# A change to a kernel

A Trainium2 kernel in raw Bass. Each change is traced through the code before it is run; then its result is given, and at the end why.

## The inputs

From the reference program:

~~~python
D_MODEL = 1024
BATCH = 1
SEQ = 512
DEPTH = 2
N_MIXERS = 2
N_HEADS = 16
HEAD_DIM = 64
ATTN_WIDTH = N_HEADS * HEAD_DIM
A_KV_HEADS = 2
A_WINDOW = 128
B_KV_HEADS = 2
CMP_BLOCK = 32
CMP_STRIDE = 16
CMP_HIDDEN = 256
SEL_BLOCK = 64
SEL_TOPK = 16
SEL_LOCAL = 2
B_WINDOW = 512
REL_BUCKETS = 32
REL_MAX_DIST = 1024
D_FF = -(-(8 * D_MODEL) // (3 * 256)) * 256
BLOCK_Q = 128
SEL_QCHUNK = 64
RMS_EPS = 1e-6
NEG_INF = -1e30
FORCE_SCORE = 1e6
N_A_LAYERS = (DEPTH + 1) // 2
N_B_LAYERS = DEPTH // 2
A_QKV_WIDTH = ATTN_WIDTH + 2 * A_KV_HEADS * HEAD_DIM
B_IN_WIDTH = ATTN_WIDTH + 6 * B_KV_HEADS * HEAD_DIM + 3 * N_HEADS
CHUNK = 64
LN_EPS = 1e-5
GMLP_HEADS = 4
GMLP_WIDTH = D_MODEL
GMLP_HEAD_DIM = GMLP_WIDTH // GMLP_HEADS
GMLP_BLOCK = 128
POOL_WINDOWS = (2, 4, 8, 16)
POOL_GROUPS = len(POOL_WINDOWS)
POOL_WIDTH = D_MODEL
POOL_GROUP_DIM = POOL_WIDTH // POOL_GROUPS
EVEN_IN = 3 * GMLP_WIDTH + 2 * POOL_WIDTH
EVEN_MIX = GMLP_WIDTH + POOL_WIDTH
MLA_HEADS = 16
def setup_inputs(seed=0):
    out = dict(first_inputs(seed))
    for name, value in second_inputs(seed + 1).items():
        if name != "x":
            out[name + "_2"] = value
    return out
def setup_inputs(seed=0):
    import zlib
    import numpy as np
    out = dict(_drawn_inputs(seed))
    spreads = {}
    factors = {'attn_norm': 4.768,
     'a_b_qkv': 5.39,
     'a_sinks': 8.0,
     'b_cmp_pos': 4.253,
     'ada_b_2': 8.0,
     'gmlp_norm_g_2': 8.0,
     'gmlp_norm_b_2': 8.0,
     'gmlp_bs_2': 8.0,
     'pool_b_2': 8.0,
     'pool_scale_2': 4.446,
     'mla_q_norm_g_2': 8.0,
     'mla_kv_norm_g_2': 8.0}
    for name, (base, spread) in spreads.items():
        noise = np.random.default_rng([zlib.crc32(name.encode()), seed]).standard_normal(out[name].shape)
        drawn = base * np.exp(spread * noise) if base else spread * noise
        out[name] = jnp.asarray(drawn.astype(out[name].dtype))
    for name, factor in factors.items():
        out[name] = (out[name] * factor).astype(out[name].dtype)
    return out
~~~

## The kernel

This version passes the check below. Parts that the changes do not touch are left out, as marked.

~~~python
from contextlib import ExitStack
import numpy as np
import concourse.bass as bass
from concourse import mybir
F32 = mybir.dt.float32
F32R = mybir.dt.float32r
I32 = mybir.dt.int32
ALU = mybir.AluOpType
ACT = mybir.ActivationFunctionType
AX_X = mybir.AxisListType.X
P = 128
SEQ, D = 512, 1024
DC = D // P
# ... lines 14 to 17 left out
DFF = 2816
FC = DFF // P
MIX = 2048
MC = MIX // P
TILES = 8
UNIT = TILES * P
RING = 4
# ... lines 25 to 34 left out
A_K, A_V, A_Q, A_O = 0, 1, 2, 10
FFN0 = 18
B_KC, B_VC, B_KS, B_VS, B_G, B_W1, B_Q, B_O = (FFN0 + 66 + n for n in (0, 1, 2, 4, 6, 7, 15, 23))
FFN1 = B_O + 8
E_V = FFN1 + 66
E_X = E_V + 8
E_U = E_X + 20
E_O = E_U + 16
O_C = E_O + 16
O_H = O_C + 4
O_O = O_H + 33
UNITS = O_O + 16
# ... lines 47 to 63 left out
MID_A, MID_FFN, MID_B, MID_E, MID_O = 2, (10, 40), 32, 62, 78
XK_A, XK_FFN, XK_B, XK_E, XK_O = 0, (8, 38), 30, 60, 76
# ... lines 66 to 69 left out
PIECES, PIECE = 4, 768
# ... lines 71 to 75 left out
def build(nc, xT, weights, cols, rows, rel, onehot, w2, posc, ada, ws, bs, pcnt, pos, out):
    ctx = ExitStack()
    with ctx:
# ... lines 79 to 86 left out
        mid = sb("mid", [P, FC, SEQ])
        xk = sb("xk", [P, 2, 2, SEQ], F32R)
# ... lines 89 to 111 left out
        qT = mid[:, 8:16, :]
        tb = [mid[:, 16 + 2 * b:18 + 2 * b, :] for b in range(2)]
        vtok = mid[:, 20:22, :]
# ... lines 115 to 122 left out
        qB = mid[:, 0:8, :]
        b_s = [mid[:, 8 + 2 * b:10 + 2 * b, :] for b in range(2)]
        b_pt = [mid[:, 12 + 2 * b:14 + 2 * b, :] for b in range(2)]
        kk = gen[0:HD, 0:2048].rearrange("p (r g t) -> p r g t", r=2, g=KV)
        ks = xk
        b_vf = [gen[:, 2048 + 512 * r:2560 + 512 * r] for r in range(2)]
        gelt = gen[:, 3072:3584].rearrange("p (v n) -> p v n", v=2)
        gfeat = mid[:, 12, :]
# ... lines 131 to 134 left out
        b_pc = [gen[:, at:at + 256].rearrange("p (e q) -> p e q", e=2) for at in (5568, 4608)]
# ... lines 136 to 142 left out
        xg = mid[:, 8:12, :].rearrange("p a t -> p (a t)")[:, 0:1984].rearrange("p (v m n) -> p v m n", v=2, m=16)
        xgs = gsp[:, 0:3968].rearrange("p (s v n) -> p s v n", s=2, v=2)
        c_s = [mid[:, 13, 256 * b:256 * b + 256].rearrange("p (e n c) -> p e n c", e=2, n=NB) for b in range(2)]
        c_p = [mid[:, 14, 256 * b:256 * b + 256].rearrange("p (e n c) -> p e n c", e=2, n=NB) for b in range(2)]
        gel = mid[:, 15, 0:248].rearrange("p (v k n) -> p v k n", v=2, k=2)
# ... lines 148 to 152 left out
        last = mid[:, 16:22, :].rearrange("p a t -> p (a t)")
# ... lines 154 to 165 left out
        zs = [mid[:, 16 + e, :] for e in range(2)]
        qn = [mid[:, 18 + k, :] for k in range(2)]
        std_kv, rstd_kv = mid[:, 20, :], mid[:, 21, :]
        qcs = gsp[:, 0:2048].rearrange("p (s k t) -> p s k t", s=2, k=2)
        qns = gsp[:, 2048:4096].rearrange("p (e s t) -> p e s t", e=2, s=2)
        ols = xk
# ... lines 172 to 181 left out
        hi_done, w_ready, unit_used = sem("hi_done"), sem("w_ready"), sem("unit_used")
        xs_hi, xs_ready = sem("xs_hi"), sem("xs_ready")
        sq_ready, sq_used, std_ready, rstd_ready = sem("sq_ready"), sem("sq_used"), sem("std_ready"), sem("rstd_ready")
        xk_hi, xk_ready, out_ready, res_ready = sem("xk_hi"), sem("xk_ready"), sem("out_ready"), sem("res_ready")
        mid_ready = sem("mid_ready")
# ... lines 187 to 199 left out
        gate_free, up_free, silu_ready = sem("gate_free"), sem("up_free"), sem("silu_ready")
# ... lines 201 to 220 left out
        u_out, za_silu = sem("u_out"), sem("za_silu")
# ... lines 222 to 239 left out
        def in_steps(eng, steps, ahead, slot):
            for s in range(ahead):
                slot(s, 0, False)
            with eng.Fori(0, PAIRS // 2 - 1) as i:
                for s in range(ahead, ahead + steps):
                    slot(s, i, False)
            for s in range(ahead, ahead + steps):
                slot(s, PAIRS // 2 - 1, True)
        def run_slot(stages, steps, s, i, last):
            for stage, lag in stages:
                m = s - lag
                if m >= steps and not last:
                    stage(m - steps, i + 1)
                elif 0 <= m < steps:
                    stage(m, i)
        block = ctx.enter_context(nc.Block())
        @block.sync
        def _(sp):
# ... lines 258 to 266 left out
            def load_units(first, end):
# ... lines 268 to 270 left out
                with sp.Fori(start // RING, end // RING) as i:
# ... lines 272 to 302 left out
            load_units(2, A_O + RING)
# ... lines 304 to 306 left out
            with sp.Fori(1, PAIRS // 2) as i:
# ... lines 308 to 315 left out
            load_units(A_O + RING, B_O + RING)
            for b in range(2):
                load_b(b, 0)
            with sp.Fori(1, PAIRS // 2) as i:
                for b in range(2):
                    load_b(b, i)
            load_units(B_O + RING, UNITS)
# ... lines 323 to 327 left out
        def _(pool):
# ... lines 329 to 335 left out
            pool.affine_select(out=ident[:, :], in_=ident[:, :], compare_op=ALU.not_equal, fill=1.0, base=0,
# ... lines 337 to 339 left out
            pool.memset(credit[:, 2:3], 0.0).then_inc(up_free, 2)
            pool.memset(credit[:, 3:4], 0.0).then_inc(mid_ready, 2)
# ... lines 342 to 344 left out
            pool.memset(credit[:, 7:8], 0.0).then_inc(u_out, 2)
            pool.memset(credit[:, 8:9], 0.0).then_inc(za_silu, 2)
# ... lines 347 to 350 left out
            def split_lo(slot, unit):
                pool.wait_ge(hi_done, unit + 1)
                pool.tensor_tensor(wsp[:, slot, 1, :], raw[:, slot, :], wsp[:, slot, 0, :].bitcast(F32),
                                   ALU.subtract).then_inc(w_ready, 1)
            with pool.Fori(0, UNITS // RING) as i:
# ... lines 356 to 360 left out
        def _(act):
            def split_hi(u, i=0):
# ... lines 363 to 365 left out
                if u >= RING:
                    act.wait_ge(unit_used, i * RING + (u + 1 - RING))
                act.activation(wsp[:, u % RING, 0, :], raw[:, u % RING, :], ACT.Copy).then_inc(hi_done, 1)
            def scaled_hi(gain, base):
                for j in range(DC):
                    if base:
                        act.wait_ge(res_ready, base - DC + j + 1)
                    else:
                        act.wait_ge(x_in[j // 4], 16)
                    act.activation(xs[:, 0, j, :], hT[:, j, :], ACT.Copy, scale=col(gain, j)).then_inc(xs_hi, 1)
            def squares(n):
                for j in range(DC):
                    if n in NORM_LN:
                        act.wait_ge(ln_cent, 8 * NORM_LN.index(n) + j + 1)
                    elif n == NORM_FINAL:
                        act.wait_ge(res_ready, RES[n] - DC + j + 1)
                    if j >= 4:
                        act.wait_ge(sq_used, 8 * n + (max(j - 4, 1) if n < NORM_FINAL else j - 3))
                    act.activation(tmp[:, j % 4, :], hT[:, j, :], ACT.Square).then_inc(sq_ready, 1)
# ... lines 385 to 396 stand in the diff
                        head(k + 1, i)
                        split_hi(u0 + k + AHEAD, i)
                for k in range(whole * RING, n):
                    if k + 1 < n:
                        head(k + 1)
                    split_hi(u0 + k + AHEAD)
            def ffn(n, u0):
                def silu(p, i):
                    act.wait_ge(gate_free, i * 2 + (2 + FC * n + p + 1))
                    act.activation(tmp[:, 2 + p, :], tmp[:, p, :], ACT.Silu).then_inc(silu_ready, 1)
# ... lines 407 to 413 stand in the diff
                        ada_piece(0, i)
# ... lines 415 to 420 stand in the diff
                        ada_piece(3, i)
# ... lines 422 to 429 stand in the diff
            act.wait_ge(cols_in, 16)
            act.wait_ge(consts, 6)
            split_hi(0)
            scaled_hi("attn0", 0)
            for u in range(1, AHEAD):
                split_hi(u)
            brow = gen[0:HEADS, 2048:2048 + BIAS_COLS]
            act.wait_ge(brow_mm, 4)
            for n in range(4):
                w = BIAS_COLS // 4
                act.activation(brow[:, w * n:w * n + w], bank[1 + n][0:HEADS, 0:w], ACT.Copy).then_inc(brow_copied, 1)
# ... lines 441 to 452 left out
            act.activation(a_ks[0:HD], a_k, ACT.Copy).then_inc(k_hi, 1)
            with act.Fori(0, 2) as i:
                for k in range(RING):
                    split_hi(A_Q + k + AHEAD, i)
            def queries_hi(b, e, loaded):
                act.wait_ge(tq_in[b], loaded)
                act.activation(qs[b][e][0], q_raw[b][e], ACT.Copy).then_inc(qs_hi, 1)
# ... lines 460 to 471 left out
                    queries_hi(0, m - 5, i * TQ_A + 2 * TQ_A)
            def a_turn(m, i):
                b, w = m % 2, (128 if m % 4 == 0 else 256)
                act.wait_ge(a_ptmm, i * 8 + (m + 1))
                act.activation(a_pt[b][:, :, 0:w], bank[2 + b].rearrange("p (e k) -> p e k", e=2)[:, :, 0:w],
                               ACT.Copy).then_inc(a_pt_ready, 1)
            act.wait_ge(unit_used, A_Q + DC)
# ... lines 479 to 484 stand in the diff
            ffn(0, FFN0)
            scaled_hi("attn1", RES[2])
            squares(2)
            for u in range(3, 6):
                split_hi(B_KC + u)
            for v in range(2):
                act.wait_ge(cmp_in, 2 * v + 2)
                act.activation(xgs[:, 0, v, :], xg[:, v].rearrange("p m n -> p (m n)"), ACT.Copy).then_inc(cmp_hi, 1)
# ... lines 493 to 495 left out
            act.activation(ks[0:HD].rearrange("p r g t -> p (r g t)"), kk.rearrange("p r g t -> p (r g t)"), ACT.Copy
# ... lines 497 to 502 left out
            for v in range(2):
                for u in range(11 + 4 * v, 15 + 3 * v):
                    split_hi(B_KC + u)
                act.wait_ge(unit_used, B_W1 + 4 * v + 4)
                act.activation(gelt[0:62, v, :], bank[v][0:62, 0:256], ACT.Gelu_apprx_tanh).then_inc(gelu_ready, 1)
            def keep_q(k, i):
                act.wait_ge(q_free, i * RING + (12 + k + 1))
                act.activation(qB[:, i * RING + k, :], q_new[:, k, :], ACT.Copy).then_inc(q_ready, 1)
# ... lines 511 to 513 left out
            def c_keep(k, i):
                act.wait_ge(c_t, i * RING + (2 + k + 1))
                act.activation(pcT[:, bass.ds(i * 8 + 2 * k, 2), :],
                               bank[6 + k % 2][:, 0:256].rearrange("p (e q) -> p e q", e=2), ACT.Copy).then_inc(c_pt, 1)
            for s in range(DC + 2):
# ... lines 519 to 525 left out
                if s == DC - 1:
                    act.wait_ge(unit_used, B_Q + DC)
# ... lines 528 to 536 left out
                    queries_hi(1, m - 5, i * TQ_B + (4 * TQ_A + TQ_B))
                if m in (13, 14) and not (isinstance(i, int) and i > 0):
                    queries_hi(0, m - 13, i * TQ_B + (4 * TQ_A + 2 * TQ_B))
            def b_turn(m, i):
                b, w = m % 2, P * ((m % 8) // 2 + 1)
                if again(i, m):
                    act.wait_ge(b_pv, i * 16 + (m - 1))
                for r in range(2):
# ... lines 545 to 550 stand in the diff
            ffn(1, FFN1)
            def modulated_hi(l):
                for j in range(DC):
                    act.wait_ge(mod_x, 16 * l + j + 1)
                    act.activation(xs[:, 0, j, :], tmp[:, j % 4, :], ACT.Identity, bias=modg[:, l, 8 + j:9 + j]
                                   ).then_inc(xs_hi, 1)
            def residual_bias(l):
                for j in range(DC):
# ... lines 559 to 575 left out
            for g in range(4):
# ... lines 577 to 581 left out
                for e in range(2):
                    split_hi(u0 + AHEAD + 2 + e)
                    act.wait_ge(unit_used, u0 + 3 + e)
                    if g:
                        act.wait_ge(mid_ready, MID_E + 2 * (g - 1) + e + 1)
                    act.activation(tmp[:, e, :], bank[2 + e][:, :], ACT.Silu).then_inc(zb_silu, 1)
                act.wait_ge(pool_x, g + 1)
                act.activation(pooled[:, 0], wsum[(g + 1) % 2][:, :, 16:], ACT.Copy).then_inc(pool_hi, 1)
                for e in range(2):
                    act.wait_ge(sv_mm, 2 * g + e + 1)
                    act.activation(mid[:, 8 + 2 * g + e, :], bank[6 + e][:, :], ACT.Copy).then_inc(sv_ready, 1)
                split_hi(u0 + AHEAD + 4)
            act.dma_start(posi, pos.partition_broadcast(P)).then_inc(pos_in, 16)
            def za(p, i):
# ... lines 596 to 601 stand in the diff
                    split_hi(E_U + AHEAD + 2 * p + 1, i)
                    za(p, i)
            out_inputs(E_O, MC, MID_E)
            act.wait_ge(trig_arg, 1)
            act.activation(sinb, arg, ACT.Sin, scale=col("sign")).then_inc(trig_ready, 1)
            act.wait_ge(trig_arg, 2)
            act.activation(cosb, turns, ACT.Sin).then_inc(trig_ready, 1)
# ... lines 609 to 612 left out
            def latent_square(n):
                k = LATENT[n]
                act.wait_ge(unit_used, O_C + n + 1)
# ... lines 616 to 625 left out
            for k in range(2):
                act.wait_ge(c_normed, k + 2)
                act.activation(qcs[:, 0, k, :], qn[k], ACT.Copy).then_inc(qc_hi, 1)
            split_hi(O_C + 6)
            split_hi(O_C + 7)
            def nope_hi(hp):
                for e in range(2):
                    act.wait_ge(uq_mm, hp * 3 + (e + 1))
                    act.activation(qns[:, e, 0, :], bank[e][:, :], ACT.Copy).then_inc(n_hi, 1)
            def keep_latent(hp, u):
                act.wait_ge(lat_mm, hp + 1)
                act.activation(ql[0], bank[4][:, :], ACT.Copy).then_inc(ql_ready, 1)
                act.wait_ge(unit_used, u + 1)
                act.activation(ql[1], bank[5][:, :], ACT.Copy).then_inc(ql_ready, 1)
# ... lines 640 to 646 left out
            def o_turn(m, hp):
# ... lines 648 to 651 left out
                act.activation(o_pt[b][:, 0:w], bank[2 + b][:, 0:w], ACT.Copy).then_inc(o_pt_ready, 1)
            def latent_hi(e, hp):
                act.wait_ge(o_pv, hp * 8 + (4 * e + 4))
                act.activation(ols[:, e, 0, :], bank[4 + e][:, :], ACT.Copy).then_inc(ol_hi, 1)
            def pair_of_heads(hp, last):
# ... lines 657 to 667 left out
                for e in range(2):
                    act.wait_ge(unit_used, hp * RING + (u0 + e + 1))
                    act.wait_ge(mid_ready, hp * 2 + (MID_O - 1 + e))
# ... lines 671 to 675 left out
                    keep_latent(hp + 1, hp * RING + (u0 + 3))
            nope_hi(0)
            split_hi(O_C + 8)
            act.wait_ge(kvt_mm, 1)
            act.activation(kvt, bank[6][:, :], ACT.Copy).then_inc(kvt_ready, 1)
            keep_latent(0, O_H + 1)
            with act.Fori(0, PAIRS - 1) as hp:
# ... lines 683 to 688 stand in the diff
                act.wait_ge(ln_scaled, j + 1)
                act.activation(hT[:, j, :], hT[:, j, :], ACT.Identity, scale=col("ln_g1", j), bias=col("ln_b1", j)
                               ).then_inc(ln_done, 1)
        @block.tensor
        def _(pe):
            def mm3(dst, w, x, first, last):
                pe.matmul(dst, w[0], x[0], start=first, stop=False)
# ... lines 696 to 703 left out
            def project(u, dst, i=0, norm=None):
# ... lines 705 to 709 left out
                x.then_inc(unit_used, 1)
# ... lines 711 to 715 left out
                    pe.matmul(bank[7][:, :], mean_w[:, :], rstd[:, :], start=True, stop=True).then_inc(sq_used, 1)
                    return
                for j in range(DC):
                    pe.wait_ge(sq_ready, 8 * n + j + 1)
                    pe.matmul(bank[7][:, :], mean_w[:, :], tmp[:, j % 4, :], start=j == 0, stop=j == DC - 1
                              ).then_inc(sq_used, 1)
            def to_tokens(dst, src):
# ... lines 723 to 733 stand in the diff
                            x.then_inc(out_ready, 1)
                    x.then_inc(unit_used, 1)
                for k in range(2):
                    unit(k)
                whole = (n - 3) // RING
                with pe.Fori(0, whole) as i:
                    for k in range(2, 2 + RING):
                        unit(k, i)
                for k in range(2 + whole * RING, n):
                    unit(k, 0, k == n - 1)
            def ffn(n, u0):
# ... lines 745 to 748 left out
                def pair(p, i):
                    for g, free in enumerate((gate_free, up_free)):
                        pe.wait_ge(free, i * 2 + (FC * n + p + 1))
                        project(u0 + 2 * p + g, bank[2 * (p % 2) + g][:, :], i)
                pair(1, 0)
                last = FC // 2 - 2
                with pe.Fori(0, last) as i:
                    pair(2, i)
                    pair(3, i)
                pe.wait_ge(ada_used, PIECES + 32 * (n + 1))
                for j in range(24):
                    x = pe.matmul(bank[6][:, j:j + 1], ada_acc[:, j * P:j * P + P], one[:, 0:1], start=True, stop=True)
# ... lines 761 to 769 stand in the diff
                pe.matmul(bank[1 + n][0:HEADS, 0:w], gen[0:33, 0:HEADS], gen[0:33, 16 + w * n:16 + w * n + w],
                          start=True, stop=True).then_inc(brow_mm, 1)
            pe.wait_ge(consts, 6)
            project(A_K, bank[0][:, :], norm=0)
            pe.wait_ge(brow_copied, 4)
            project(A_V, bank[1][:, :])
            mean_square(0)
            with pe.Fori(0, 2) as i:
# ... lines 778 to 802 left out
            def a_values(m, i):
# ... lines 804 to 808 left out
                for e in range(2):
                    for kb, at in enumerate(blocks):
                        x = pe.matmul(bank[4 + b][:, e * HD:e * HD + HD], a_pt[b][:, e, kb * P:kb * P + P],
                                      vtok[:, 0, pp * HD + at * P:pp * HD + at * P + HD],
                                      start=kb == 0, stop=kb == len(blocks) - 1)
                x.then_inc(a_pv, 1)
            def a_turn_out(m, i):
                b, blk = m % 2, m % 4
                pe.wait_ge(a_o_ready, i * 8 + (m + 1))
                if blk == 0:
                    pe.wait_ge(mid_ready, i * 2 + (m // 4 + 1))
                pe.transpose(bank[6 + m // 4][:, blk * P:blk * P + P], a_o[b], ident[:, :]).then_inc(a_ot, 1)
            pe.wait_ge(q_ready, DC)
            pe.wait_ge(v_feat, 1)
            to_tokens(bank[1], a_vf).then_inc(v_mm, 1)
            pe.wait_ge(vtok_ready, 1)
# ... lines 825 to 832 stand in the diff
            project(B_VC, bank[1][:, :])
            mean_square(2)
            for r in range(2):
                project(B_KS + r, bank[2 + r][:, :])
            for r in range(2):
                project(B_VS + r, bank[4 + r][:, :])
            project(B_G, bank[6][:, :])
            for v in range(2):
                pe.wait_ge(cmp_in_ready, v + 1)
                for m in range(16):
# ... lines 843 to 847 left out
                    if m % 4 == 3:
                        x.then_inc(unit_used, 1)
# ... lines 850 to 932 left out
            def b_turn_out(m, i):
# ... lines 934 to 937 left out
                if blk == 0:
                    pe.wait_ge(mid_ready, i * 2 + (MID_B + pp))
                pe.transpose(bank[7][:, blk * P:blk * P + P], b_o[blk % 2], ident[:, :]).then_inc(b_ot, 1)
            pe.wait_ge(q_ready, 2 * DC)
            pe.wait_ge(k_ready, 2)
            def b_slot(s, i, last):
                if s == 2:
                    c_turn(RING - 1, KV - 1)
                if s == 3:
# ... lines 947 to 954 stand in the diff
                    pe.wait_ge(res_ready, RES[4 + l] + j + 1)
                    x = pe.matmul(bank[0][:, :], mean_w[:, :], hT[:, j, :], start=j == 0, stop=j == DC - 1)
                x.then_inc(ln_mean, 1)
                mean_square(NORM_LN[l])
            mean_square(NORM_FINAL)
            for n in range(2):
                for q in range(4):
# ... lines 962 to 969 left out
                    x.then_inc(unit_used, 1)
            for g in range(4):
# ... lines 972 to 1001 left out
                                k == 0, k == 1)
                x.then_inc(unit_used, 1)
            pe.wait_ge(x_ready, 8)
            pe.wait_ge(zb_silu, 8)
            with pe.Fori(0, DC // 2) as i:
                for p in range(2):
                    pe.wait_ge(u_out, i * 2 + (p + 1))
# ... lines 1009 to 1019 stand in the diff
                project(O_C + n, bank[LATENT[n]][:, :], norm=MOD_X[1] if n == 0 else None)
                if n in (1, 2):
                    ks_of, at = (((2,), 5), ((0, 1), 4))[n - 1]
                    pe.wait_ge(c_sq, 2 * n - 1)
                    for k in ks_of:
                        x = pe.matmul(bank[at][:, :], mean_w[:, :], tmp[:, k, :], start=k == ks_of[0],
                                      stop=k == ks_of[-1])
                    x.then_inc(c_mean, 1)
            def queries(hp, u, i):
                unit_ready(u, i)
                for n in range(4):
# ... lines 1031 to 1034 left out
                    x.then_inc(uq_mm if n < 3 else unit_used, 1)
            def latent_queries(hp, u, i):
                pe.wait_ge(n_ready, hp * 2 + 2)
                for e in range(2):
                    x = mm3(bank[4 + e][:, :], tile(u, 2 + e), [qns[:, e, h, :] for h in range(2)], True, True)
                    x.then_inc(unit_used if e else lat_mm, 1)
            def values(hp, u, i, last):
# ... lines 1042 to 1044 left out
                for e in range(2):
                    x = mm3(bank[6 + e][:, :], tile(u, e), [ols[:, e, h, :] for h in range(2)], True, True)
                    x.then_inc(unit_used if last and e else uv_mm, 1)
# ... lines 1048 to 1072 left out
            def pair_of_heads(hp, last):
                u0 = O_H + 2
                pe.wait_ge(ql_ready, hp * 2 + 2)
                pe.wait_ge(mid_ready, hp * 2 + MID_O)
# ... lines 1077 to 1096 left out
            for blk in range(NB):
                x = pe.transpose(bank[6][:, blk * P:blk * P + P], kvn[:, blk * P:blk * P + P], ident[:, :])
            x.then_inc(kvt_mm, 1)
            pe.wait_ge(c_std, 2)
            unit_ready(O_H + 1)
            latent_queries(0, O_H + 1, 0)
            pe.wait_ge(kvt_ready, 1)
# ... lines 1104 to 1111 stand in the diff
            steps = 0
            def step(x):
                nonlocal steps
                x.then_inc(vec_step, 1)
                steps += 1
                dve.wait_ge(vec_step, steps)
            def scaled_lo(n, gain):
                for j in range(DC):
                    dve.wait_ge(xs_hi, 8 * n + j + 1)
                    dve.scalar_tensor_tensor(out=xs[:, 1, j, :], in0=hT[:, j, :], scalar=col(gain, j),
                                             in1=xs[:, 0, j, :].bitcast(F32), op0=ALU.mult, op1=ALU.subtract
                                             ).then_inc(xs_ready, 1)
            def rms(n):
                if n < NORM_FINAL:
                    for j in range(1, DC):
                        dve.wait_ge(sq_ready, 8 * n + j + 1)
                        if j > 1:
                            dve.wait_ge(sq_used, 8 * n + j - 1)
                        dve.tensor_tensor(rstd[:, :], tmp[:, j % 4, :], tmp[:, 0, :] if j == 1 else rstd[:, :], ALU.add
                                          ).then_inc(sq_used, 1)
# ... lines 1132 to 1146 stand in the diff
                    if m < DC - 1:
                        dve.wait_ge(out_ready, out_base + m + 1)
                    else:
                        dve.wait_ge(unit_used, u0 + n)
                    if layer is not None:
                        dve.wait_ge(alpha_done, 8 * layer + m + 1)
                        x = dve.scalar_tensor_tensor(out=hT[:, m, :], in0=bank[m][:, :],
# ... lines 1154 to 1161 left out
            def ffn(n, u0):
                def pair(p, i):
                    dve.wait_ge(unit_used, i * RING + (u0 + 2 * p + 1))
                    dve.tensor_tensor(tmp[:, p, :], bank[2 * p][:, :], rstd[:, :], ALU.mult).then_inc(gate_free, 1)
                    dve.wait_ge(unit_used, i * RING + (u0 + 2 * p + 2))
                    dve.tensor_tensor(mid[:, i * 2 + p, :], bank[2 * p + 1][:, :], rstd[:, :], ALU.mult
                                      ).then_inc(up_free, 1)
                    dve.wait_ge(up_free, i * 2 + (2 + FC * n + p + 1))
                    dve.wait_ge(silu_ready, i * 2 + (FC * n + p + 1))
                    dve.tensor_tensor(mid[:, i * 2 + p, :], mid[:, i * 2 + p, :], tmp[:, 2 + p, :], ALU.mult
                                      ).then_inc(mid_ready, 1)
                def ada_piece(k, i):
                    at = ada_acc[:, k * PIECE:(k + 1) * PIECE]
                    dve.wait_ge(ada_used, i * PIECES + (32 * n + k + 1))
                    dve.wait_ge(ada_in[k % 2], i * 32 + (256 * n + 16 * (k // 2 + 1)))
                    dve.scalar_tensor_tensor(out=at, in0=ada_st[k % 2], scalar=cond[:, bass.ds(i, 1)], in1=at,
                                             op0=ALU.mult, op1=ALU.add).then_inc(ada_used, 1)
                dve.wait_ge(cond_ready, 1)
                with dve.Fori(0, DC) as i:
# ... lines 1181 to 1184 left out
                last = FC // 2 - 1
                with dve.Fori(DC, last) as i:
# ... lines 1187 to 1196 left out
                if n:
                    b = colp[:, COL["ln_b0"]:COL["ln_b0"] + 8]
                    step(dve.tensor_tensor(shift, b, modc[:, n, 8:16], ALU.mult))
                    step(dve.tensor_tensor(shift, shift, modc[:, n, 0:8], ALU.add))
                    step(dve.tensor_scalar(modg[:, n, 24:32], b, ALPHA, None, ALU.mult))
                else:
                    step(dve.tensor_copy(shift, modc[:, n, 0:8]))
# ... lines 1204 to 1209 stand in the diff
            dve.wait_ge(cols_in, 16)
            scaled_lo(0, "attn0")
            dve.wait_ge(rows_in, 16)
            step(dve.tensor_scalar(negsink[:, :], row("sinks", HEADS), -1.0, None, ALU.mult))
            step(dve.tensor_scalar(bq8[:, :], colp[:, COL["bq"]:COL["bq"] + DC], HD ** -0.5, None, ALU.mult))
            rms(0)
            dve.wait_ge(unit_used, A_K + 1)
# ... lines 1217 to 1221 left out
            dve.wait_ge(unit_used, A_V + 1)
            dve.tensor_tensor(a_vf, bank[1][:, :], rstd[:, :], ALU.mult).then_inc(v_feat, 1)
            dve.wait_ge(k_hi, 1)
            dve.tensor_tensor(a_ks[HD:P], a_k, a_ks[0:HD].bitcast(F32), ALU.subtract).then_inc(k_ready, 1)
            with dve.Fori(0, 2) as i:
                for k in range(RING):
                    c = i * RING + k
                    dve.wait_ge(unit_used, i * RING + (A_Q + k + 1))
# ... lines 1230 to 1238 left out
            def queries_lo(b, e, n):
                dve.wait_ge(qs_hi, n + (e + 1))
                dve.tensor_tensor(qs[b][e][1], q_raw[b][e], qs[b][e][0].bitcast(F32), ALU.subtract).then_inc(qs_ready, 1)
            def a_bias(m, i):
# ... lines 1243 to 1258 left out
                dve.tensor_tensor(stat[:, b, 6:8], stat[:, b, 2:4], sinks, ALU.subtract).then_inc(a_sk, 1)
# ... lines 1260 to 1263 left out
            def a_norm(m, i):
# ... lines 1265 to 1269 left out
            def a_outputs(m, i):
# ... lines 1271 to 1275 left out
                for e in range(2):
                    x = dve.tensor_scalar(a_o[b][:, e * HD:e * HD + HD], bank[4 + b][:, e * HD:e * HD + HD],
                                          stat[:, b, 12 + e:13 + e], None, ALU.mult)
                x.then_inc(a_o_ready, 1)
            def a_keep(m, i):
                if m % 4 == 3:
                    dve.wait_ge(a_ot, i * 8 + (m + 1))
                    dve.tensor_copy(mid[:, i * 2 + m // 4, :], bank[6 + m // 4][:, :]).then_inc(mid_ready, 1)
            for e in range(2):
                queries_lo(0, e, 0)
            in_steps(dve, 8, 6, lambda s, i, last: run_slot(
                ((a_norm, 2), (a_bias, 0), (a_outputs, 3), (a_keep, 4)), 8, s, i, last))
            out_inputs(DC, 0)
            step(dve.memset(ada_acc, 0.0))
            add_out(A_O, DC, 0, "bo")
            scaled_lo(1, "ffn0")
            rms(1)
            ffn(0, FFN0)
            scaled_lo(2, "attn1")
            for b in range(2):
                dve.memset(c_s[b], NEG).then_inc(b_cleared, 1)
            dve.memset(vcz, 0.0).then_inc(b_cleared, 1)
            dve.memset(kcz, 0.0).then_inc(b_cleared, 1)
            rms(2)
            for v in range(2):
                dve.wait_ge(unit_used, B_KC + v + 1)
# ... lines 1302 to 1308 left out
            for v in range(2):
                dve.wait_ge(cmp_x, v + 1)
                by16 = x2[:, v].rearrange("p g (c m two) -> p m g c two", m=8, two=2)
                for half in range(2):
                    at = pos2[:, v * 16 + 8 * half:v * 16 + 8 * half + 8].unsqueeze(2).unsqueeze(3)
                    dve.tensor_tensor(xg[:, v, 8 * half:8 * half + 8, :].rearrange("p m (g c) -> p m g c", g=KV),
                                      by16[:, :, :, half:half + NCMP, 0], at.to_broadcast([P, 8, KV, NCMP]), ALU.add
                                      ).then_inc(cmp_in, 1)
            for v in range(2):
                dve.wait_ge(cmp_hi, v + 1)
                dve.tensor_tensor(xgs[:, 1, v, :], xg[:, v].rearrange("p m n -> p (m n)"), xgs[:, 0, v, :].bitcast(F32),
                                  ALU.subtract).then_inc(cmp_in_ready, 1)
            dve.memset(gelt, 0.0).then_inc(b_cleared, 1)
            for r in range(2):
                dve.wait_ge(unit_used, B_KS + r + 1)
# ... lines 1324 to 1328 left out
            dve.tensor_tensor(ks[HD:P].rearrange("p r g t -> p (r g t)"), kk.rearrange("p r g t -> p (r g t)"),
                              ks[0:HD].rearrange("p r g t -> p (r g t)").bitcast(F32), ALU.subtract).then_inc(k_ready, 1)
            for r in range(2):
                dve.wait_ge(unit_used, B_VS + r + 1)
                dve.tensor_tensor(b_vf[r], bank[4 + r][:, :], rstd[:, :], ALU.mult).then_inc(v_feat, 1)
            dve.wait_ge(unit_used, B_G + 1)
# ... lines 1335 to 1354 left out
            def b_query(k, i):
                dve.wait_ge(q_ready, i * RING + (DC + k + 1 - RING))
                dve.wait_ge(unit_used, i * RING + (B_Q + k + 1))
                dve.scalar_tensor_tensor(out=q_new[:, k, :], in0=bank[k][:, :], scalar=HD ** -0.5, in1=rstd[:, :],
                                         op0=ALU.mult, op1=ALU.mult).then_inc(q_free, 1)
            def c_softmax(k, i):
# ... lines 1361 to 1375 left out
                dve.tensor_tensor(pr.rearrange(rows), sc.rearrange(rows),
                                  c_st[:, 0, :].unsqueeze(2).to_broadcast([P, 8, 32]), ALU.subtract).then_inc(c_shift, 1)
# ... lines 1378 to 1401 left out
            def b_bias(m, i):
# ... lines 1403 to 1418 left out
            def b_norm(m, i):
# ... lines 1420 to 1426 left out
            def b_outputs(m, i):
# ... lines 1428 to 1433 left out
                src = bank[6]
                dve.tensor_scalar(o, src[:, HD:2 * HD], stat[:, b, 10:11], None, ALU.mult).then_inc(b_part, 1)
                dve.wait_ge(b_part, i * 32 + (2 * m + 1))
                dve.scalar_tensor_tensor(out=o, in0=src[:, 2 * HD:3 * HD], scalar=stat[:, b, 11:12], in1=o,
                                         op0=ALU.mult, op1=ALU.add).then_inc(b_part, 1)
                dve.wait_ge(b_part, i * 32 + (2 * m + 2))
                dve.tensor_tensor(o, src[:, 0:HD], o, ALU.add).then_inc(b_o_ready, 1)
            def b_keep(m, i):
# ... lines 1442 to 1449 stand in the diff
            scaled_lo(3, "ffn1")
            rms(3)
            ffn(1, FFN1)
            def modulate(l):
                def rest(j):
                    dve.wait_ge(xs_hi, 8 * MOD_X[l] + j + 1)
                    dve.scalar_tensor_tensor(out=xs[:, 1, j, :], in0=tmp[:, j % 4, :], scalar=modg[:, l, 8 + j:9 + j],
                                             in1=xs[:, 0, j, :].bitcast(F32), op0=ALU.add, op1=ALU.subtract
# ... lines 1458 to 1468 left out
            def centre(l):
                dve.wait_ge(ln_mean, l + 1)
                for j in range(DC):
                    dve.wait_ge(res_ready, RES[4 + l] + j + 1)
                    dve.tensor_tensor(hT[:, j, :], hT[:, j, :], bank[0][:, :], ALU.subtract).then_inc(ln_cent, 1)
# ... lines 1474 to 1480 left out
            for n in range(2):
                dve.wait_ge(unit_used, E_V + 4 * n + 4)
# ... lines 1483 to 1490 left out
                for q in range(8):
                    dve.tensor_scalar(vt[:, q // 2, 2 * n + q % 2, :],
                                      bank[4 * n + q // 2][:, (q % 2) * 256:(q % 2) * 256 + 256],
                                      vag[:, 8 * n + q, 0:1], vsd[:, 8 * n + q, 1:2], ALU.subtract, ALU.mult
                                      ).then_inc(v_c, 1)
                at = vt[:, :, 2 * n:2 * n + 2, :]
                full = [P, NB, 2, 256]
                dve.wait_ge(v_c, 8 * n + 8)
                step(dve.tensor_tensor(at, at, row("gn_g", 256).unsqueeze(1).unsqueeze(1).to_broadcast(full), ALU.mult))
                dve.tensor_tensor(at, at, row("gn_b", 256).unsqueeze(1).unsqueeze(1).to_broadcast(full), ALU.add
                                  ).then_inc(v_ready, 1)
            for g, window in enumerate(WINDOWS):
                u0 = E_X + 5 * g
                for e in range(2):
                    dve.wait_ge(unit_used, u0 + e + 1)
# ... lines 1506 to 1516 left out
                dve.scalar_tensor_tensor(out=dst[:, :, 32:], in0=src[:, :, 32:], scalar=1.0 / window, in1=xp[:, :, 32:],
                                         op0=ALU.mult, op1=ALU.subtract)
                dve.tensor_tensor(dst[:, :, 16:32], head16, xp[:, :, 16:32], ALU.subtract).then_inc(pool_x, 1)
                dve.wait_ge(pool_hi, g + 1)
                dve.tensor_tensor(pooled[:, 1], dst[:, :, 16:], pooled[:, 0].bitcast(F32), ALU.subtract
                                  ).then_inc(pool_split, 1)
                dve.wait_ge(unit_used, u0 + 5)
                for e in range(2):
                    j = 2 * g + e
                    dve.tensor_scalar(mid[:, j, :], bank[4 + e][:, :], col("pool_b", j), col("pool_s", j), ALU.add, ALU.mult
                                      ).then_inc(y_out, 1)
                for e in range(2):
# ... lines 1529 to 1531 left out
                    dve.tensor_tensor(mid[:, j, :], mid[:, j, :], tmp[:, e, :], ALU.mult).then_inc(mid_ready, 1)
# ... lines 1533 to 1536 left out
            for n, (shift, dst) in enumerate(((0.0, arg), (0.25, turns))):
                work = dst
                whole = cosb
                step(dve.tensor_scalar(whole, ang, INV_2PI, shift, ALU.mult, ALU.add))
                step(dve.tensor_scalar(whole, whole, MAGIC, None, ALU.add))
                step(dve.tensor_scalar(whole, whole, -MAGIC, None, ALU.add))
                step(dve.scalar_tensor_tensor(out=work, in0=whole, scalar=-TWO_PI[0], in1=ang, op0=ALU.mult, op1=ALU.add))
                for part in TWO_PI[1:]:
                    step(dve.scalar_tensor_tensor(out=work, in0=whole, scalar=-part, in1=work, op0=ALU.mult, op1=ALU.add))
# ... lines 1546 to 1551 stand in the diff
                    dve.wait_ge(unit_used, i * RING + (E_U + 2 * p + 1))
                    dve.tensor_tensor(a, a, bank[2 * p][:, :], ALU.mult).then_inc(u_out, 1)
                    dve.wait_ge(u_out, i * 2 + (2 + p + 1))
                    dve.wait_ge(za_silu, i * 2 + (2 + p + 1))
                    dve.tensor_tensor(a, a, tmp[:, p, :], ALU.mult).then_inc(mid_ready, 1)
            out_inputs(MC, XK_E)
            add_out(E_O, MC, 28, layer=0)
            centre(0)
# ... lines 1560 to 1569 left out
            for k in range(2):
                dve.wait_ge(qc_hi, k + 1)
                dve.tensor_tensor(qcs[:, 1, k, :], qn[k], qcs[:, 0, k, :].bitcast(F32), ALU.subtract).then_inc(qc_ready, 1)
            dve.wait_ge(trig_ready, 2)
            dve.wait_ge(unit_used, O_C + 4)
# ... lines 1575 to 1579 left out
            def nope_lo(hp):
                for e in range(2):
                    dve.wait_ge(n_hi, hp * 2 + (e + 1))
                    dve.tensor_tensor(qns[:, e, 1, :], bank[e][:, :], qns[:, e, 0, :].bitcast(F32), ALU.subtract
                                      ).then_inc(n_ready, 1)
            def rotate(hp, u):
                dve.wait_ge(unit_used, u + 1)
# ... lines 1587 to 1602 left out
            def latent_lo(e, hp):
                dve.wait_ge(ol_hi, hp * 2 + (e + 1))
                dve.tensor_tensor(ols[:, e, 1, :], bank[4 + e][:, :], ols[:, e, 0, :].bitcast(F32), ALU.subtract
                                  ).then_inc(ol_ready, 1)
            def pair_of_heads(hp, last):
# ... lines 1608 to 1618 left out
                for e in range(2):
                    if last and e:
                        dve.wait_ge(unit_used, hp * RING + (u0 + 3))
                    else:
                        dve.wait_ge(uv_mm, hp * 2 + (e + 1))
                    dve.wait_ge(z_ready, hp * 2 + (e + 1))
                    dve.tensor_tensor(mid[:, hp * 2 + e, :], bank[6 + e][:, :], zs[e], ALU.mult).then_inc(mid_ready, 1)
                if not last:
                    rotate(hp + 1, hp * RING + (u0 + 2))
            nope_lo(0)
            rotate(0, O_H)
# ... lines 1630 to 1635 stand in the diff
            for j in range(DC):
                dve.tensor_tensor(hT[:, j, :], hT[:, j, :], rstd[:, :], ALU.mult).then_inc(ln_scaled, 1)
def in_units(w):
    n = w.shape[1] // P
    return w.reshape(DC, P, n, P).transpose(2, 1, 0, 3).reshape(n, P, UNIT)
def out_units(w):
    return w.reshape(-1, P, UNIT)
# ... lines 1643 to 1646 left out
def pack_weights(x):
    a, b, e, o = x["a_w_qkv"][0], x["b_w_in"][0], x["e_w_in_2"][0], x["o_w_in_2"][0]
    def ffn(n):
        gu = in_units(x["ffn_w_gu"][n])
        return [pairs_of(gu[:FC], gu[FC:]), out_units(x["ffn_w_down"][n])]
# ... lines 1652 to 1679 left out
        last = [uv[:, h - 2], uv[:, h - 1]] if h else [np.zeros((P, 2 * P), np.float32)]
# ... lines 1681 to 1739 left out
~~~

## The check

Each version is built for the chip and then run in the instruction-level simulator with its race detector on. The run must end, and the outputs must be finite and agree with the reference within bounds. A version can fail by a data race, a semaphore race, a deadlock, NaN or inf, wrong values, a read of memory that it has not written, or a refusal by the build. The simulator fills memory that was never written with NaN and refuses most reads of bytes that still belong to an earlier tile. The race detector takes semaphore waits and drains, with what follows from them, as order. Queue order serves between TensorE's matmuls and transposes, except in the row-tile case below; on another engine it does not order a compute instruction's write after an earlier compute instruction's read, whatever the distance. It also counts as data races, when nothing orders them, two engines on one PSUM bank and 32-partition quadrant, reads included; two matmuls from different row tiles of one tiling mode into one bank and quadrant; and two Pool instructions in which different Q7 cores both read or both write the same 16 partitions, the cores being counted from each operand's start partition. A wait on an engine's compute instruction covers its earlier compute instructions. Most reads of SBUF or PSUM bytes last written under another tensor's name are refused, padding included.

## Change 1, to the kernel above

~~~diff
--- before.py
+++ after.py
@@ -385,12 +385,14 @@
                 act.wait_ge(sq_used, 8 * n + 8)
                 act.activation(stdb[:, :], bank[7][:, :], ACT.Sqrt,
                                bias=eps[:, 1:2] if n in NORM_LN else eps[:, 0:1]).then_inc(std_ready, 1)
+            def first_input(base):
+                act.wait_ge(mid_ready, base + 1)
+                act.activation(xk[:, 0, 0, :], mid[:, 0, :], ACT.Copy).then_inc(xk_hi, 1)
             def out_inputs(u0, n, base):
                 def head(k, i=0):
                     act.wait_ge(mid_ready, i * RING + (base + k + 1))
                     act.wait_ge(unit_used, i * RING + (u0 + k - 1))
                     act.activation(xk[:, k % 2, 0, :], mid[:, i * RING + k, :], ACT.Copy).then_inc(xk_hi, 1)
-                head(0)
                 whole = (n - 1) // RING
                 with act.Fori(0, whole) as i:
                     for k in range(RING):
@@ -407,7 +409,7 @@
                 def ada_piece(k, i):
                     act.wait_ge(ada_used, i * PIECES + (32 * n + k + 3))
                     act.dma_start(ada_st[k % 2], ada[n, i, :, k * PIECE:(k + 1) * PIECE]).then_inc(ada_in[k % 2], 16)
-                def pairs(i, modulation):
+                def pairs(i, modulation, last=False):
                     split_hi(u0 + 3, i)
                     silu(0, i)
                     if modulation:
@@ -415,6 +417,8 @@
                         ada_piece(1, i)
                     split_hi(u0 + 4, i)
                     split_hi(u0 + 5, i)
+                    if last:
+                        first_input(MID_FFN[n])
                     silu(1, i)
                     if modulation:
                         ada_piece(2, i)
@@ -422,8 +426,9 @@
                     split_hi(u0 + 6, i)
                 with act.Fori(0, DC) as i:
                     pairs(i, True)
-                with act.Fori(DC, FC // 2) as i:
+                with act.Fori(DC, FC // 2 - 1) as i:
                     pairs(i, False)
+                pairs(FC // 2 - 1, False, True)
                 out_inputs(u0 + 2 * FC, FC, MID_FFN[n])
             act.dma_start(colp[:, :], cols).then_inc(cols_in, 16)
             act.dma_start(rowp[:, :], rows.partition_broadcast(P)).then_inc(rows_in, 16)
@@ -479,6 +484,7 @@
             for e in range(2):
                 queries_hi(0, e, TQ_A)
             in_steps(act, 8, 4, lambda s, i, last: run_slot(((a_turn, 2), (a_soft, 0)), 8, s, i, last))
+            first_input(MID_A)
             out_inputs(A_O, DC, MID_A)
             scaled_hi("ffn0", 8)
             squares(1)
@@ -545,6 +551,7 @@
                     act.wait_ge(b_t, i * 32 + (2 * m + r + 1))
                     act.activation(b_pt[b][:, r, 0:w], bank[4 + r][:, 0:w], ACT.Copy).then_inc(b_pt_ready, 1)
             in_steps(act, 16, 6, lambda s, i, last: run_slot(((b_turn, 2), (b_soft, 0)), 16, s, i, last))
+            first_input(MID_B)
             out_inputs(B_O, DC, MID_B)
             scaled_hi("ffn1", RES[3])
             squares(3)
@@ -596,6 +603,7 @@
                 act.wait_ge(unit_used, i * RING + (E_U + 2 * p + 2))
                 act.wait_ge(mid_ready, i * 2 + (MID_E + DC + p - 1))
                 act.activation(tmp[:, p, :], bank[2 * p + 1][:, :], ACT.Silu).then_inc(za_silu, 1)
+            first_input(MID_E)
             with act.Fori(0, DC // 2) as i:
                 for p in range(2):
                     split_hi(E_U + AHEAD + 2 * p, i)
@@ -683,6 +691,8 @@
                 pair_of_heads(hp, False)
             pair_of_heads(PAIRS - 1, True)
             act.wait_ge(unit_used, O_O)
+            act.wait_ge(unit_used, O_O)
+            first_input(MID_O)
             out_inputs(O_O, MC, MID_O)
             squares(NORM_LN[1])
             for j in range(DC):
@@ -723,11 +733,13 @@
                 for blk in range(NB):
                     x = pe.transpose(dst[:, blk * P:blk * P + P], src[:, blk * P:blk * P + P], ident[:, :])
                 return x
-            def project_out(u0, n, xk_base):
+            def project_out(u0, n, xk_base, free, taken_out, count):
                 def unit(k, i=0, last=False):
                     pe.wait_ge(xk_ready, i * RING + (xk_base + k + 1))
                     unit_ready(u0 + k, i)
-                    for m in range(DC):
+                    for at, m in enumerate(free + [m for m in range(DC) if m not in free] if k == 0 else range(DC)):
+                        if k == 0 and at == len(free):
+                            pe.wait_ge(taken_out, count)
                         x = mm3(bank[m][:, :], tile(u0 + k, m), [xk[:, k % 2, h, :] for h in range(2)],
                                 k == 0, last)
                         if last and m < DC - 1:
@@ -761,9 +773,8 @@
                 x.then_inc(mod_mm, 1)
                 pair(2, last)
                 pair(3, last)
-                pe.wait_ge(up_free, 2 + FC * (n + 1))
                 pe.wait_ge(mod_ready, n + 1)
-                project_out(u0 + 2 * FC, FC, XK_FFN[n])
+                project_out(u0 + 2 * FC, FC, XK_FFN[n], [4, 5, 6, 7], up_free, 2 + FC * (n + 1))
             pe.wait_ge(rel_in, 32)
             for n in range(4):
                 w = BIAS_COLS // 4
@@ -825,8 +836,7 @@
             pe.wait_ge(k_ready, 1)
             in_steps(pe, 8, 6, lambda s, i, last: run_slot(
                 ((a_transpose, 2), (a_scores, 0), (a_values, 3), (a_turn_out, 4)), 8, s, i, last))
-            pe.wait_ge(mid_ready, MID_A + DC)
-            project_out(A_O, DC, 0)
+            project_out(A_O, DC, 0, [0, 1, 2, 3, 4, 5], mid_ready, MID_A + DC)
             ffn(0, FFN0)
             pe.wait_ge(res_ready, RES[2])
             project(B_KC, bank[0][:, :], norm=2)
@@ -947,8 +957,7 @@
                     pe.wait_ge(c_pt, 2 + DC)
                 run_slot(((b_transpose, 2), (b_scores, 0), (b_values, 3), (b_turn_out, 4)), 16, s, i, last)
             in_steps(pe, 16, 8, b_slot)
-            pe.wait_ge(mid_ready, MID_B + DC)
-            project_out(B_O, DC, XK_B)
+            project_out(B_O, DC, XK_B, [0, 1, 2, 3, 4, 5, 6], mid_ready, MID_B + DC)
             ffn(1, FFN1)
             def layer_norm(l):
                 for j in range(DC):
@@ -1009,11 +1018,9 @@
                     project(E_U + 2 * p, bank[2 * p][:, :], i)
                     pe.wait_ge(za_silu, i * 2 + (p + 1))
                     project(E_U + 2 * p + 1, bank[2 * p + 1][:, :], i)
-            pe.wait_ge(u_out, 2 + DC)
-            pe.wait_ge(za_silu, 2 + DC)
             pe.wait_ge(sv_ready, DC)
             pe.wait_ge(y_out, DC)
-            project_out(E_O, MC, XK_E)
+            project_out(E_O, MC, XK_E, [4, 5, 6, 7], mid_ready, MID_E + MC)
             layer_norm(0)
             pe.wait_ge(ln_cent, DC)
             for n in range(4):
@@ -1104,8 +1111,7 @@
             with pe.Fori(0, PAIRS - 1) as hp:
                 pair_of_heads(hp, False)
             pair_of_heads(PAIRS - 1, True)
-            pe.wait_ge(mid_ready, MID_O + MC)
-            project_out(O_O, MC, XK_O)
+            project_out(O_O, MC, XK_O, [0, 1, 2, 3, 4, 5], mid_ready, MID_O + MC)
             layer_norm(1)
         @block.vector
         def _(dve):
@@ -1132,15 +1138,20 @@
                 dve.wait_ge(std_ready, n + 1)
                 dve.reciprocal(rstd[:, :], stdb[:, :]).then_inc(rstd_ready, 1)
                 dve.wait_ge(rstd_ready, n + 1)
+            def first_input(xk_base):
+                dve.wait_ge(xk_hi, xk_base + 1)
+                dve.tensor_tensor(xk[:, 0, 1, :], mid[:, 0, :], xk[:, 0, 0, :].bitcast(F32), ALU.subtract
+                                  ).then_inc(xk_ready, 1)
             def out_inputs(n, xk_base):
                 def rest(k, i=0):
                     dve.wait_ge(xk_hi, i * RING + (xk_base + k + 1))
                     dve.tensor_tensor(xk[:, k % 2, 1, :], mid[:, i * RING + k, :], xk[:, k % 2, 0, :].bitcast(F32),
                                       ALU.subtract).then_inc(xk_ready, 1)
-                with dve.Fori(0, n // RING) as i:
-                    for k in range(RING):
+                whole = (n - 1) // RING
+                with dve.Fori(0, whole) as i:
+                    for k in range(1, 1 + RING):
                         rest(k, i)
-                for k in range(n - n % RING, n):
+                for k in range(1 + whole * RING, n):
                     rest(k)
             def add_out(u0, n, out_base, bias=None, layer=None):
                 for m in range(DC):
@@ -1204,6 +1215,7 @@
                     step(dve.memset(modg[:, n, 24:32], 0.0))
                 dve.tensor_scalar(modg[:, n, 16:24], g, ALPHA, None, ALU.mult).then_inc(mod_ready, 1)
                 pair(0, last)
+                first_input(XK_FFN[n])
                 pair(1, last)
                 out_inputs(FC, XK_FFN[n])
                 add_out(u0 + 2 * FC, FC, 7 * (2 * n + 1))
@@ -1442,8 +1454,11 @@
                 if m % 8 == 7:
                     dve.wait_ge(b_ot, i * 8 + 4 * (m // 8) + 4)
                     dve.tensor_copy(mid[:, i * 2 + m // 8, :], bank[7][:, :]).then_inc(mid_ready, 1)
-            in_steps(dve, 16, 8, lambda s, i, last: run_slot(
-                ((b_norm, 2), (b_bias, 0), (b_outputs, 3), (b_keep, 4)), 16, s, i, last))
+            def b_slot(s, i, last):
+                if last and s == 16 + 3:
+                    first_input(XK_B)
+                run_slot(((b_norm, 2), (b_bias, 0), (b_outputs, 3), (b_keep, 4)), 16, s, i, last)
+            in_steps(dve, 16, 8, b_slot)
             out_inputs(DC, XK_B)
             step(dve.memset(ada_acc, 0.0))
             add_out(B_O, DC, 14)
@@ -1546,6 +1561,7 @@
                 if n:
                     step(dve.tensor_scalar(work, work, np.pi / 2, None, ALU.add))
                 dve.tensor_scalar(work, work, PI, -PI, ALU.min, ALU.max).then_inc(trig_arg, 1)
+            first_input(XK_E)
             with dve.Fori(0, DC // 2) as i:
                 for p in range(2):
                     a = mid[:, i * 2 + (8 + p), :]
@@ -1630,6 +1646,7 @@
             with dve.Fori(0, PAIRS - 1) as hp:
                 pair_of_heads(hp, False)
             pair_of_heads(PAIRS - 1, True)
+            first_input(XK_O)
             out_inputs(MC, XK_O)
             add_out(O_O, MC, 35, layer=1)
             centre(1)
~~~

### Trace

1. The diff, hunk by hunk.
 - ACT gains `first_input(base)`, which waits on `mid_ready`, writes `xk[:,0,0,:]` and increments `xk_hi`. `head(0)` leaves ACT `out_inputs`.
 - ACT `ffn` peels its last trip, with `first_input` before `silu(1)`.
 - ACT `first_input` is added for A, B, E and O.
 - `project_out` takes a list of free banks and a later wait. Its five calls drop or move their waits on `mid_ready`, `up_free`, `u_out` and `za_silu`.
 - DVE gains `first_input(xk_base)`, which writes `xk[:,0,1,:]` and increments `xk_ready`. DVE `out_inputs` now starts at k=1.
 - DVE calls are added in `ffn`, in `b_slot` at s=19, before the E loop and after the O pairs.

2. ACT `ffn`, last trip. `FC//2-1` is 10, and the loop covers 8 and 9. `split_hi(u0+5, 10)` waits for `unit_used` u0+42, which is pair 20 complete. PE reaches that without the new input. `first_input` waits for `mid_ready` 11 (n=0) or 41 (n=1), met by the first trip's product in tile 0. DVE runs `pair(0,10)`, then waits for `xk_hi` 9 or 39, and ACT issues that before `silu(1)`. Could DVE and ACT wait on each other here? `silu(1)` needs a `gate_free` that comes later from DVE, and it is issued after `first_input`, so no cycle forms.

3. FFN banks. Unit 0 starts with banks 4 to 7. Bank 6 held the modulation columns, and `pe.wait_ge(mod_ready, n + 1)` remains. Banks 0 to 3 come after `up_free` 2+22(n+1), which is DVE's last up read, and the last gate read is earlier on DVE. `xk` slot 0 was last read by the previous `project_out`, and the `unit_used` values ACT has already waited on lie far beyond it. These places hold.

4. B. `ks = xk`, so the early write could hit keys still in use. ACT's `in_steps` ends with `b_turn(15)`, which waits for `b_t` of turn 15. PE issues that transpose after `b_scores(15)`, and TensorE matmuls complete in program order, as the Trainium skill's TensorE page states. The keys are therefore free. DVE calls `first_input(XK_B)` at s=19, after `b_outputs(15)` at s=18, so the read of `bank[6]` precedes `xk_ready`. ACT's copies from banks 4 and 5 precede `xk_hi`. Bank 7 is held until `mid_ready` 40, after `b_keep(15)`. `b_turn_out(15)` precedes `project_out` on PE, so `b_keep(15)` cannot starve.

5. E. Unit 0 uses banks 4 to 7 after `sv_ready` 8 and `y_out` 8, which cover ACT's copies from banks 6 and 7 and DVE's reads of banks 4 and 5. Banks 0 to 3 wait for `mid_ready` 62+16=78. That follows DVE's own bank reads and its `za_silu` waits, so ACT's Silu reads are covered too. Tile 0 is final at `mid_ready` 63. The aliases in lines 148 to 152 and 154 to 165 are left out, so whether another E buffer shares `xk` cannot be settled.

6. O. `ols = xk`. ACT waits for `unit_used` O_O, now twice, and the second wait is redundant. DVE's last pair waits for 28+O_H+2+3 = O_H+33 = O_O. DVE calls `first_input(XK_O)` after its reads of banks 6 and 7. The counts agree.

7. A, ACT side. After `in_steps(act, 8, 4, ...)` comes `first_input(MID_A)`: it waits for `mid_ready` 3, writes `xk[:,0,0,:]`, and sets `xk_hi` to 1. Then `out_inputs(A_O, DC, MID_A)` runs `head(1)` to `head(7)`, taking `xk_hi` to 8.

8. A, DVE side. Which line writes `xk[:,0,1,:]` for k=0? The printed lines are `in_steps(dve, 8, 6, lambda s, i, last: run_slot(((a_norm, 2), (a_bias, 0), (a_outputs, 3), (a_keep, 4)), 8, s, i, last))`, then `out_inputs(DC, 0)`. No hunk falls between old lines 1204 and 1442, and the offset is 12 lines behind the hunk at 1204 and again at 1442, so nothing was inserted there. The new `out_inputs` with n=8 has `whole` = 7//4 = 1. Its loop gives k=1..4 and its tail `range(5, 8)` gives 5, 6, 7. That is seven `rest` calls where there were eight, and `first_input` is not called for A.

9. Run of A's `project_out(A_O, DC, 0, ...)`.
 - `rest(1)` waits for `xk_hi` 2 and raises `xk_ready` to 1. Unit 0's wait for 1 is met by the wrong increment, and PE reads `xk[:,0,1,:]` with no remainder for tile 0 in it.
 - `head(2)` waits for `unit_used` A_O+1, so it follows unit 0. `rest(2)` raises `xk_ready` to 2 and unit 1 goes.
 - Middle trip: `head(5)` waits for `unit_used` A_O+4. `rest(5)` raises `xk_ready` to 5, and unit 4 goes.
 - Near the end: `head(7)` waits for A_O+6, given by unit 5. `rest(7)` raises `xk_ready` to 7, and unit 6 goes.
 - Unit 7 waits for `xk_ready` 8. Only seven increments exist.

10. Could a later increment supply the eighth? DVE next runs the memset of `ada_acc` and then `add_out(A_O, DC, 0, "bo")`, which waits for `out_ready` 1, and only the last unit increments that. The next `xk_ready` increments stand in `ffn`, behind it. ACT goes to `scaled_hi("ffn0", 8)` and waits for `res_ready`, which `add_out` supplies. PE waits on DVE, DVE on PE and ACT on DVE, for ever.

11. Does unit 0's stale read fail sooner? Each reuse of slot 0 is ordered: `rest(2)` follows `xk_hi` 3, which follows unit 0's `unit_used`. No unordered pair appears. Whether those bytes were written before depends on where `a_ks` lies, and that line is left out. If they were unwritten, NaN would enter the PSUM sums. Those sums are not read, because `add_out` never starts.

12. Weighing. The hang at unit 7 of A's output projection is certain on every schedule. The wrong remainder in unit 0 comes earlier but stays in PSUM. NaN, or a refusal at that read, is possible only if nothing had filled the half-slot. The forecast is a deadlock: `xk_ready` stops at 7 while PE waits for 8.

Verdict before the run: it deadlocks (chance of passing: 2 in 100).

### Result

The version read memory that it had not written, or went out of bounds.

~~~text
RuntimeError: Attempt to read data for sbuf tensor xk (id: 11) accessed memory that's uninitialized
~~~

## Trying a fix

Step 8 found it: DVE never calls `first_input(XK_A)`. The uninitialized `xk` is likely the half-slot `xk[:, 0, 1, :]` of steps 9 and 11, read before the hang. The repair must supply that call, after `a_outputs(7)` and before `a_keep(7)`, so the early start survives.

~~~diff
--- before.py
+++ after.py
@@ -1296,6 +1296,9 @@
             for e in range(2):
                 queries_lo(0, e, 0)
-            in_steps(dve, 8, 6, lambda s, i, last: run_slot(
-                ((a_norm, 2), (a_bias, 0), (a_outputs, 3), (a_keep, 4)), 8, s, i, last))
+            def a_slot(s, i, last):
+                if last and s == 8 + 3:
+                    first_input(XK_A)
+                run_slot(((a_norm, 2), (a_bias, 0), (a_outputs, 3), (a_keep, 4)), 8, s, i, last)
+            in_steps(dve, 8, 6, a_slot)
             out_inputs(DC, 0)
             step(dve.memset(ada_acc, 0.0))
~~~

The remainder of tile 0 is written before `xk_ready` reaches 1, and the seven `rest` calls bring the count to 8. At slot 11 only `a_keep(7)` is left, so the reads of banks 4 and 5 precede `xk_ready` and banks 6 and 7 wait for `mid_ready` 10. ACT gives `xk_hi` 1 without needing `a_keep(7)`. The main risk is an E buffer that shares `xk` in a left-out line, where the early write could race. Chance of passing: 85 in 100.

The patched version passed the check.

The pass confirms that the missing DVE call was the fault, and the E risk named in the forecast did not show; the patched version was not run on a chip. The message names `xk` but no line. Up to the hang, unit 0's read of `xk[:, 0, 1, :]` is the only read of `xk` that the missing call leaves without its write, so it is the read that was refused. The patch cures and gives up no part of the change. A call right after `in_steps(dve, 8, 6, ...)` would also mend it, but would put `a_keep(7)` before unit 0's first banks.

## Why change 1 failed

The deciding rule, no read before a write, is the check's, and the message applies it. Before the change `rest` ran from k = 0, so the first `xk_ready` increment meant that both halves of slot 0 were filled. A chip would be harmed by the code's own counts: garbage remainder, then unit 7 waiting for an increment that never comes (not run).

The trace in hindsight. Steps 8 to 10 found the missing call and counted correctly, but the ranking in steps 11 and 12 failed. Step 11 says "Whether those bytes were written before depends on where `a_ks` lies" and "Those sums are not read", and step 12 puts the hang first. That forecast holds only if an earlier writer had filled the half-slot, and no printed line shows one. Step 11 also treated a bad read as mattering only once its result is consumed, but the simulator refuses the read itself. Step 12 named that refusal, yet called the hang "certain on every schedule", which in the simulator needs the half-slot to have been filled.

Both printed aliases, `ks = xk` and `ols = xk`, are used later than A's unit 0. Step 9's own order puts unit 0 well before unit 7, so on the printed lines the read fails first. The hang is a real second consequence that the failing run never reached, and the patched version lacks it.

To carry over. When a change peels the first trip of a producer loop into a helper, check that every call site on every engine gained the helper. If one did not, ask which increment releases the first consumer and whether its bytes were ever written, before counting on to the hang at the end.
